# A change to a kernel

A Trainium2 kernel in raw Bass. Each change is traced through the code before it is run; then its result is given, and at the end why.

## The inputs

From the reference program:

~~~python
D_MODEL = 1024
BATCH = 1
SEQ = 256
DEPTH = 2
GRID_W = 64
N_Q_HEADS = 8
N_KV_HEADS = 2
HEAD_DIM = 64
Q_BLOCK = 128
ROPE_THETA = 10000.0
ATTN_WIDTH = N_Q_HEADS * HEAD_DIM
KV_WIDTH = N_KV_HEADS * HEAD_DIM
SGU_GROUPS = 8
SGU_WIDTH = 512
SGU_GROUP_DIM = SGU_WIDTH // SGU_GROUPS
SGU_CHUNK = 128
Q_END = ATTN_WIDTH
K_END = Q_END + KV_WIDTH
V_END = K_END + KV_WIDTH
Z_END = V_END + 2 * SGU_WIDTH
GA_END = Z_END + D_MODEL
IN_COLS = GA_END + D_MODEL
N_EXPERTS = 64
TOP_K = 8
N_GROUPS = 8
TOPK_GROUPS = 4
EXPERT_FF = 256
SHARED_FF = 256
ROUTED_SCALE = 2.5
MOE_BLOCK = 128
ALPHA = (2 * DEPTH) ** 0.25
BETA = (8 * DEPTH) ** -0.25
D_A = D_MODEL // 2
HEAD_A = 64
N_HEADS_A = D_A // HEAD_A
LORA_DECAY = 64
LORA_ICLR = 64
LORA_GATE = 128
N_DIR = 2
C_RWKV = 3 * D_A + N_DIR * LORA_DECAY + N_DIR * LORA_ICLR + LORA_GATE
RWKV_SPLITS = [D_A, 2 * D_A, 3 * D_A, 3 * D_A + N_DIR * LORA_DECAY,
               3 * D_A + N_DIR * LORA_DECAY + N_DIR * LORA_ICLR]
def setup_inputs(seed=0):
    out = dict(first_inputs(seed))
    for name, value in second_inputs(seed + 1).items():
        if name != "x":
            out[name + "_2"] = value
    return out
def setup_inputs(seed=0):
    import zlib
    import numpy as np
    out = dict(_drawn_inputs(seed))
    spreads = {}
    factors = {'q_scale': 8.0,
     'k_scale': 8.0,
     'sgu_ln_g': 7.632,
     'sgu_ln_b': 8.0,
     'b_spatial': 8.0,
     'norm_ffn1_2': 3.84,
     'k_k_2': 27.564,
     'ln_x_g_2': 24.168,
     'ln_x_b_2': 20.463,
     'q_gain_2': 5.321,
     'k_gain_2': 5.486,
     'subln_g_2': 14.353,
     'norm_ffn2_2': 5.274}
    for name, (base, spread) in spreads.items():
        noise = np.random.default_rng([zlib.crc32(name.encode()), seed]).standard_normal(out[name].shape)
        drawn = base * np.exp(spread * noise) if base else spread * noise
        out[name] = __import__('jax').numpy.asarray(drawn.astype(out[name].dtype))
    for name, factor in factors.items():
        out[name] = (out[name] * factor).astype(out[name].dtype)
    return out
~~~

## The kernel

This version passes the check below. Parts that the changes do not touch are left out, as marked.

~~~python
import math
from contextlib import ExitStack
import numpy as np
import concourse.bass as bass
from concourse import mybir
from concourse.alu_op_type import AluOpType as ALU
ACT = mybir.ActivationFunctionType
F32 = mybir.dt.float32
F32R = mybir.dt.float32r
AX = mybir.AxisListType.X
P = 128
D = 1024
S = 256
DT = D // P
MT = S // P
DEPTH = 2
BANK = 512
# ... lines 18 to 26 left out
E, TOPK, NG, PG, KEEP_G = 64, 8, 8, 8, 4
OCT = 8
FF = 256
# ... lines 30 to 43 left out
CH = 64
# ... lines 45 to 47 left out
CAP = 64
STATIC = E // 2
SPILL = S * TOPK // (CAP + 1)
SPILL_COLS = 32
PAIRS = STATIC + SPILL_COLS // 2
TURN_COLS = E + SPILL_COLS
A_SLOTS, A_W = 4, 4096
B_SLOTS, B_W = 4, 2048
# ... lines 56 to 68 left out
    def take(self, key, bank):
        assert key not in self.uses, key
        self.uses[key] = (bank, self.count[bank])
        self.count[bank] += 1
    def claim(self, pe, key):
        b, n = self.uses[key]
        assert self.claims[b] == n, key
        self.claims[b] += 1
        if n:
            pe.wait_ge(self.freed[b], n)
        return self.t[b]
    def fill(self, ins, key):
        ins.then_inc(self.filled[self.uses[key][0]], 1)
    def read(self, eng, key):
        b, n = self.uses[key]
        eng.wait_ge(self.filled[b], n + 1)
        return self.t[b]
    def free(self, ins, key):
        ins.then_inc(self.freed[self.uses[key][0]], 1)
    def evacuated(self, eng, key):
        b, n = self.uses[key]
        eng.wait_ge(self.freed[b], n + 1)
# ... lines 91 to 100 left out
class Splits:
# ... lines 102 to 108 left out
    def part(self, name, arena, at, lo, n):
        view = arena[:, lo:lo + n]
        self.twin(view, name, at + 4 * lo)
        return view
# ... lines 113 to 124 left out
    def value(self, ap):
        return self(ap).bitcast(F32)
def first_block(nc, a, x_tok, consts):
    with ExitStack() as ctx:
        def sb(name, shape):
            return ctx.enter_context(nc.sbuf_tensor("f_" + name, shape, F32))
        parts_of = Splits(nc, ctx, "f_")
        def sem(name):
            return ctx.enter_context(nc.semaphore("f_" + name))
        ident, cosr, sinr, jlt = consts["ident"], consts["cos"], consts["sin"], consts["jlt"]
# ... lines 135 to 137 left out
        ARENA = 16384
        arena_at = nc.sbuf_base
        arena = sb("arena", [P, ARENA])
        chosen = ctx.enter_context(nc.sbuf_tensor("f_chosen", [P, SPILL_COLS], mybir.dt.int32))
        lnp = sb("lnp", [P, 2, D])
        gate_b = sb("gate_b", [P, D])
        silu_g = sb("silu_g", [P, 2, BANK])
        hid = parts_of.buffer("hid", [P, 2, BANK])
# ... lines 146 to 159 left out
        def part(n):
            at[0] += n
            assert at[0] <= ARENA, at
            return arena[:, at[0] - n:at[0]]
        tmp = part(2560)
        p_tok = part(MT * TOKC).rearrange("p (m c) -> p m c", m=MT)
        gates = part(2 * DT * S).rearrange("p (t s) -> p t s", s=S)
        turned = part(2304)
        qT = part(4 * S).rearrange("p (t s) -> p t s", s=S)
        kT = part(KVH * S).rearrange("p (t s) -> p t s", s=S)
        wsT = part(SG * P).rearrange("p (g i) -> p g i", g=SG)
        oaT = part(4 * S).rearrange("p (t s) -> p t s", s=S)
        obT = wsT.rearrange("p g i -> p (g i)").rearrange("p (t s) -> p t s", s=S)
        qkr = turned[:, 0:MT * QKW].rearrange("p (m c) -> p m c", m=MT)
        kdup = turned[:, MT * QKW:MT * QKW + MT * 4 * HD * 2]
        kdup = kdup.rearrange("p (m c) -> p m c", m=MT)
        yT = turned[:, 0:DT * S].rearrange("p (t s) -> p t s", s=S)
        v_ln = p_tok[:, :, 0:SGU]
        u0, v0 = QKW + KVW, QKW + KVW + SGU
        prob = tmp[:, 0:1024].rearrange("p (b m s) -> p b m s", b=2, m=MT)
        probT = tmp[:, 1024:2048].rearrange("p (b t s) -> p b t s", b=2, t=MT)
# ... lines 181 to 194 stand in the diff
        pwT = arena[0:E, 10240:10240 + 2 * S]
        spill = arena[0:E, 11264:11264 + 4 + 3 * SPILL_COLS]
        iota_cap, iota_spill = consts["moe"][:, 0:CAP], consts["moe"][0:E, 64:96]
        earlier_e, row_of_e = consts["moe"][0:E, 96:160], consts["moe"][0:E, 160:161].broadcast_to([E, P])
        minus_cap, first_row = consts["moe"][0:E, 161:162].broadcast_to([E, P]), consts["moe"][:, 162:163]
        ones_sq, upto = one[:, :].broadcast_to([P, P]), consts["moe"][:, 168:296]
        ws_nat = hid[:, :, :].rearrange("p a b -> p (a b)").rearrange("p (g j) -> p g j", g=SG)
        sums = hid_high
        late_sums, late_part = [lnp[:, h, :].rearrange("p (b c) -> p b c", b=2) for h in range(2)]
        sgu_ln = silu_g
        s_go = sem("layer_cleared")
        names = ["a_slot0", "a_slot1", "a_slot2", "a_slot3", "b_slot0", "b_slot1", "b_slot2",
                 "b_slot3", "early_summed", "late_summed", "early_used", "late_used", "pool_steps", "cond_ready", "mod_ready",
# ... lines 208 to 214 stand in the diff
        cleared = range(min(nums), max(nums) + 1)
        assert len(cleared) == len(nums) and s_go.num not in cleared
        params_landed, ln1_landed, ln2_landed = sem("params_landed"), sem("ln1_landed"), sem("ln2_landed")
        a_landed = [each[f"a_slot{i}"] for i in range(A_SLOTS)]
        b_landed = [each[f"b_slot{i}"] for i in range(B_SLOTS)]
        early_summed, late_summed = each["early_summed"], each["late_summed"]
        early_used, late_used = each["early_used"], each["late_used"]
        pool_steps = each["pool_steps"]
        mod_ready, rotated = each["mod_ready"], each["rotated"]
        vln_ready, gated_ready, max_ready = each["vln_ready"], each["gated_ready"], each["max_ready"]
        prob_ready, merged, var_ready = each["prob_ready"], each["merged"], each["var_ready"]
        std_ready, x_ready, weights_ready = each["std_ready"], each["x_ready"], each["weights_ready"]
        dve_steps, x_high_ready, x_low_ready = each["dve_steps"], each["x_high_ready"], each["x_low_ready"]
# ... lines 228 to 234 stand in the diff
        arrived, cond_ready = each["arrived"], each["cond_ready"]
        rows_landed = each["rows_landed"]
        filled = [each[f"bank_filled{i}"] for i in range(8)]
        freed = [each[f"bank_freed{i}"] for i in range(8)]
        banks = Banks([ctx.enter_context(nc.psum_tensor(f"f_bank{i}", [P, BANK], F32)) for i in range(8)],
                      filled, freed)
# ... lines 241 to 278 left out
        banks.take("router", 2)
        for g in range(2):
            banks.take(("gate2", g), g)
# ... lines 282 to 303 stand in the diff
            return b % 3 == 2
        def statics(slots, first, n):
            return sum(1 for t in range(n % slots, n + 1, slots) if t < first or not spills((t - first) // 2))
# ... lines 307 to 323 left out
        last_use |= {a_wa: ("branch", DT - 1), a_wb: ("branch", DT - 1), a_out: ("out", 0, 1),
                     a_out + 1: ("out", 1, 1), a_shared: ("u", "shared")}
        def slotA(n):
            return ringA[:, n % A_SLOTS, :]
        def slotB(n):
            return ringB[:, n % B_SLOTS, :]
# ... lines 330 to 340 left out
        def leave(eng, l):
            eng.nop().then_inc(arrived, 1)
# ... lines 343 to 346 left out
        def _(sp):
            with sp.Fori(0, DEPTH) as l:
# ... lines 349 to 383 left out
                def gate_up_down(nA, nB, srcs):
                    gu = slotA(nA).rearrange("p (h k c) -> p h k c", h=2, k=DT)
# ... lines 386 to 389 left out
                    sp.dma_start(slotB(nB).rearrange("p (k c) -> p k c", k=2),
                                 srcs[2].rearrange("(k p) c -> p k c", p=P)
                                 ).then_inc(b_landed[nB % B_SLOTS], 16)
# ... lines 393 to 396 left out
                def gate_up(turn, e):
# ... lines 398 to 401 left out
                    for half, name in enumerate(("w_gate", "w_up")):
                        sp.dma_start(slotA(a_exp + turn)[:, half * 2048:(half + 1) * 2048],
                                     a[name][l, e].rearrange("(p k) c -> p (k c)", p=P)
                                     ).then_inc(a_landed[(a_exp + turn) % A_SLOTS], 16)
                def down_rows(turn, e):
                    if turn == B_SLOTS - 1:
                        sp.wait_ge(shared_done, 1)
                    elif turn >= B_SLOTS:
                        banks.read(sp, ("down", (turn - B_SLOTS) // 2, 1))
                    sp.dma_start(slotB(1 + turn), a["w_down"][l, e].rearrange("(p k) c -> p (k c)", p=P)
                                 ).then_inc(b_landed[(1 + turn) % B_SLOTS], 16)
# ... lines 413 to 424 left out
                sp.wait_ge(arrived, 4)
                sp.sem_clear(cleared)
                sp.nop().then_inc(s_go, 1)
        @block.gpsimd
        def _(pool):
            with pool.Fori(0, DEPTH) as l:
# ... lines 431 to 460 left out
                def fetch(dst, name, turn, landed):
                    i = turn - E
# ... lines 463 to 467 left out
                for b in filter(spills, range(PAIRS)):
                    banks.read(pool, ("up", b - 2))
# ... lines 470 to 474 left out
                    banks.read(pool, ("down", b - 2, 1))
                    for j in range(2):
                        n = 1 + 2 * b + j
                        fetch(slotB(n), "w_down", columns(b) + j, spill_b[spill_pairs(b) % 2 * 2 + j])
# ... lines 479 to 481 left out
        def _(pe):
            mm = nc.tensor.matmul
            turn = nc.tensor.transpose
            def landed(n):
                pe.wait_ge(a_landed[n % A_SLOTS], 32 * (n // A_SLOTS + 1))
            def to_features(name, src, n_banks):
                for b in range(n_banks):
                    ps = banks.claim(pe, (name, b))
                    for t in range(2):
                        for m in range(MT):
                            o = t * S + m * P
                            last = turn(ps[:, o:o + P], src[:, m, (2 * b + t) * P:(2 * b + t + 1) * P],
                                        ident[:, :])
                    banks.fill(last, (name, b))
            def gate_rows(name, first):
                for g in range(2):
                    ps = banks.claim(pe, (name, g))
                    for t in range(4):
                        j = first + 4 * g + t
                        last = mm(ps[:, t * P:(t + 1) * P], mod[:, j:j + 1].broadcast_to([P, P]),
                                  ident[:, :], start=True, stop=True)
                    banks.fill(last, (name, g))
            def hidden(ps, w):
                for t in range(2):
                    for k in range(DT):
# ... lines 507 to 528 stand in the diff
                    if spills(b):
                        o = spill_pairs(b)
                        pe.wait_ge(spill_a[o % 2 * 2 + j], l * (32 * n_spilled) + 32 * (o // 2 + 1))
                    else:
                        pe.wait_ge(a_landed[n % A_SLOTS], 32 * statics(A_SLOTS, a_exp, n))
                    gu.append(slotA(n).rearrange("p (h k c) -> p h k c", h=2, k=DT))
# ... lines 535 to 541 stand in the diff
                banks.evacuated(pe, ("hidT", b))
                wd = []
                for j in range(2):
# ... lines 545 to 548 left out
                    else:
                        pe.wait_ge(b_landed[n % B_SLOTS], 16 * statics(B_SLOTS, 1, n))
                    wd.append(slotB(n).rearrange("p (k c) -> p k c", k=2))
                for n in range(2):
                    ps = banks.claim(pe, ("down", b, n))
                    for k in range(2):
                        for j in range(2):
                            last = mm(ps[j * CAP:(j + 1) * CAP, :], hidT[:, k, j * CAP:(j + 1) * CAP],
                                      wd[j][:, k, n * 512:(n + 1) * 512], start=(k == 0), stop=(k == 1))
# ... lines 558 to 573 stand in the diff
            def add_to_tokens(b, n, m):
                if m == 0:
                    banks.evacuated(pe, ("down", b, n))
                    if n == 0:
                        banks.evacuated(pe, ("selT", b))
                for part in (y_high, y_low):
                    last = mm(banks.t[2 * m + n][:, :], parts_of(selT[:, b % 2, m * P:(m + 1) * P]),
                              parts_of(part[:, n, :]), start=False, stop=False, skip_group_check=True)
                return last
            pe.wait_ge(consts["landed"], consts["count"])
            pe.wait_ge(consts["x_landed"], 32)
            with pe.Fori(0, DEPTH) as l:
# ... lines 586 to 588 left out
                banks.fill(turn(ps[:, 0:ROWS], rows[:, :], ident[0:ROWS, 0:ROWS]), "cols")
# ... lines 590 to 719 left out
                for i in range(4):
                    m, half = i // 2, i % 2
                    ps = banks.claim(pe, ("x_tok", i))
                    for q in range(4):
                        last = turn(ps[:, q * P:(q + 1) * P], hT[:, 4 * half + q, m * P:(m + 1) * P], ident[:, :])
# ... lines 725 to 732 left out
                gate_rows("gate2", 5 * DT)
                landed(a_shared)
                shared = slotA(a_shared).rearrange("p (h k c) -> p h k c", h=2, k=DT)
                ps = banks.claim(pe, ("g", "shared"))
                banks.fill(hidden(ps, shared[:, 0]), ("g", "shared"))
# ... lines 738 to 743 left out
                for m in range(MT):
                    last = mm(ps[0:E, 2 * E:2 * E + 1], mask[:, m, :], one[:, :], start=(m == 0), stop=(m == MT - 1))
# ... lines 746 to 751 stand in the diff
                for n, src in enumerate((place_of, weight_of)):
                    for m in range(MT):
                        last = turn(ps[0:E, n * S + m * P:n * S + (m + 1) * P], src[:, m, 0:E], ident[:, :])
                banks.fill(last, "turned")
# ... lines 756 to 811 stand in the diff
        def _(act):
            f = nc.scalar.activation
# ... lines 814 to 816 left out
            def modulate(name, bank, shift, scale):
                ps = banks.read(act, (name, bank))
                for t in range(2):
                    j = 2 * bank + t
                    last = f(hT[:, j, :], ps[:, t * S:(t + 1) * S], ACT.Identity,
                             bias=mod[:, shift + j:shift + j + 1], scale=modp1[:, scale + j:scale + j + 1])
# ... lines 823 to 831 stand in the diff
                f(cond[:, :], cols[:, MODS + SG:ROWS], ACT.Silu).then_inc(cond_ready, 1)
                act.wait_ge(mod_ready, 1)
# ... lines 834 to 852 left out
                for h in range(QH + 1):
                    if 1 <= h <= 4:
                        take_gates(3 + h)
                    if h < QH:
# ... lines 857 to 860 left out
                        for m in range(MT):
                            last = f(prob[:, h % 2, m, :], ps[:, m * S:(m + 1) * S], ACT.Exp,
                                     bias=small[:, 104 + 2 * (h % 2) + m:105 + 2 * (h % 2) + m],
                                     scale=HD ** -0.5,
# ... lines 865 to 879 left out
                for i in range(4):
                    m, half = i // 2, i % 2
                    ps = banks.read(act, ("x_tok", i))
                    f(parts_of(x_high[:, m, :, half * 64:(half + 1) * 64]).rearrange("p k s -> p s k"),
# ... lines 884 to 893 stand in the diff
                        f(silu_t, ps[:, 0:FF], ACT.Silu).then_inc(silu_ready, 1)
# ... lines 895 to 911 stand in the diff
        def _(dve):
            v = nc.vector
# ... lines 914 to 917 left out
            with dve.Fori(0, DEPTH) as l:
                step = Chain(dve, dve_steps)
                def modulate(name, bank, shift, scale):
                    ps = banks.read(dve, (name, bank))
                    for t in range(2):
                        j = 2 * bank + t
                        last = ts(hT[:, j, :], ps[:, t * S:(t + 1) * S], modp1[:, scale + j:scale + j + 1],
                                  mod[:, shift + j:shift + j + 1], ALU.mult, ALU.add)
# ... lines 926 to 939 stand in the diff
                        banks.free(v.tensor_copy(gate_b[:, g * 512:(g + 1) * 512], ps[:, :]), (name, g))
                    for g in range(2):
                        banks.evacuated(dve, (name, g))
                def residual(ps, m, n, done):
                    t = tmp[:, 512 * n:512 * (n + 1)] if done is not None else \
                        silu_g[:, n, :]
# ... lines 946 to 953 left out
                def norm_x(n, landed, done):
# ... lines 955 to 964 left out
                    for m in range(MT):
                        last = ts(x_tok[:, m, :], x_tok[:, m, :], mv[:, m, 0:1], small[:, 64 + m:65 + m],
                                  ALU.subtract, ALU.mult)
# ... lines 968 to 1116 left out
                for i in range(4):
                    m, half = i // 2, i % 2
                    dve.wait_ge(x_high_ready, i + 1)
                    ps = banks.t[banks.uses[("x_tok", i)][0]]
                    high, low = [part[:, m, :, half * 64:(half + 1) * 64] for part in (x_high, x_low)]
                    last = tt(parts_of(low).rearrange("p k s -> p s k"), ps[:, :].rearrange("p (s k) -> p s k", k=DT),
                              parts_of.value(high).rearrange("p k s -> p s k"), ALU.subtract)
                    banks.free(last, ("x_tok", i))
                dve.nop().then_inc(x_low_ready, 4)
# ... lines 1126 to 1158 left out
                dve.nop().then_inc(mask_ready, 1)
# ... lines 1160 to 1162 left out
                v.scalar_tensor_tensor(weight_of[:, :, 0:E], tokens(r(4)), ROUTED_SCALE,
# ... lines 1164 to 1166 left out
                dve.nop().then_inc(places_ready, 1)
                for b in range(2):
                    select(b)
                count = ps[0:E, MT * E:MT * E + 1]
                step(ts(spill[:, 0:1], count, CAP + 0.5, None, ALU.is_gt))
                step(v.scalar_tensor_tensor(spill[:, 1:2], count, 2 * CAP + 0.5, spill[:, 0:1], ALU.is_gt, ALU.add))
                last = v.scalar_tensor_tensor(spill[:, 2:3], count, 3 * CAP + 0.5, spill[:, 1:2], ALU.is_gt, ALU.add)
# ... lines 1174 to 1179 stand in the diff
                banks.evacuated(dve, "before")
                step(ts(since, iota_spill, spill[:, 3:4], None, ALU.subtract))
# ... lines 1182 to 1192 stand in the diff
                                  ps[:, n * 64:(n + 1) * 64].rearrange("p (m e) -> p m e", m=MT))
# ... lines 1194 to 1221 stand in the diff
                    for n in range(2):
                        residual(banks.t[2 * m + n], m, n, None)
                norm_x(4, ln2_landed, 2)
                leave(dve, l)
def second_block(nc, a, x_tok, consts):
    with ExitStack() as ctx:
        def sb(name, shape):
            return ctx.enter_context(nc.sbuf_tensor("s_" + name, shape, F32))
        parts_of = Splits(nc, ctx, "s_")
        def sem(name):
            return ctx.enter_context(nc.semaphore("s_" + name))
        ident = consts["ident"]
# ... lines 1234 to 1243 left out
        ARENA = 29072
        arena_at = nc.sbuf_base
        arena = sb("arena", [P, ARENA])
# ... lines 1247 to 1267 left out
        def view(lo, n, dims=None, **kw):
            assert lo + n <= ARENA, (lo, n)
            ap = arena[:, lo:lo + n]
            return ap.rearrange(dims, **kw) if dims else ap
        ringB = parts_of.part("ringB", arena, arena_at, 0, B_SLOTS * B_W).rearrange("p (b c) -> p b c", b=B_SLOTS)
        silu_g = view(8192, 1024, "p (b c) -> p b c", b=2)
        hid = parts_of.part("hid", arena, arena_at, 9216, 1024).rearrange("p (b c) -> p b c", b=2)
# ... lines 1275 to 1331 left out
        each = {n: sem(n) for n in names}
# ... lines 1333 to 1336 left out
        b_landed = [each[f"b_slot{i}"] for i in range(B_SLOTS)]
# ... lines 1338 to 1348 left out
        merged, dve_steps, arrived = each["merged"], each["dve_steps"], each["arrived"]
# ... lines 1350 to 1352 left out
        banks = Banks([ctx.enter_context(nc.psum_tensor(f"s_bank{i}", [P, BANK], F32)) for i in range(8)],
                      filled, freed)
# ... lines 1355 to 1452 left out
        def slotB(n):
            return ringB[:, n % B_SLOTS, :].rearrange("p (k c) -> p k c", k=2)
# ... lines 1455 to 1457 left out
        def leave(eng, l):
            eng.nop().then_inc(arrived, 1)
            eng.wait_ge(s_go, l + 1)
        @block.sync
        def _(sp):
            with sp.Fori(0, DEPTH) as l:
# ... lines 1464 to 1472 left out
                def load_up(f, s):
# ... lines 1474 to 1476 left out
                    gu = slotA(n).rearrange("p (h k c) -> p h k c", h=2, k=DT)
# ... lines 1478 to 1481 left out
                def load_down(f, s):
# ... lines 1483 to 1485 left out
                    sp.dma_start(slotB(s), w[l, s * FF:(s + 1) * FF, :].rearrange("(k p) c -> p k c", p=P)
                                 ).then_inc(b_landed[s % B_SLOTS], 16)
# ... lines 1488 to 1519 left out
                sp.wait_ge(arrived, 4)
                sp.sem_clear(cleared)
                sp.nop().then_inc(s_go, 1)
# ... lines 1523 to 1545 left out
        def _(pe):
            mm = nc.tensor.matmul
            turn = nc.tensor.transpose
# ... lines 1549 to 1576 left out
            def ffn(f, l):
# ... lines 1578 to 1586 left out
                for s in range(STEPS + 1):
                    if s < STEPS:
                        n = ffn_first[f] + s
                        pe.wait_ge(lowA_ready, (f // 2) * STEPS + s + 1)
                        gu, gu_high = [w.rearrange("p (h k c) -> p h k c", h=2, k=DT)
# ... lines 1592 to 1596 left out
                    if s:
# ... lines 1598 to 1600 left out
                        wd = slotB(r)
# ... lines 1602 to 1875 left out
        def _(act):
# ... lines 1877 to 1882 left out
            def take(key, dst, view_, func=ACT.Copy, **kw):
                banks.free(f(dst, view_(banks.read(act, key)), func, **kw), key)
            def split_up(k, s):
# ... lines 1886 to 1889 left out
                f(parts_of(highA[:, s % 2, :]), slotA(n), ACT.Copy).then_inc(highA_ready, 1)
            def split_down(k, s):
                fills = s // B_SLOTS + 1 + (k // 2) * ((STEPS - 1 - s % B_SLOTS) // B_SLOTS + 1)
                act.wait_ge(b_landed[s % B_SLOTS], 16 * fills)
                if s >= 2:
                    act.wait_ge(down_done, (k // 2) * (STEPS - 1) + s - 1)
                f(parts_of(highB[:, s % 2, :]), ringB[:, s % B_SLOTS, :], ACT.Copy).then_inc(highB_ready, 1)
            def norm(k, at):
# ... lines 1898 to 1908 left out
                for b in range(2):
                    key = ("xT", k, b)
                    ps = banks.read(act, key)
                    for t in range(2):
                        j = 2 * b + t
                        last = f(hT[:, j, :], ps[:, t * S:(t + 1) * S], ACT.Copy, scale=cols[:, at + j:at + j + 1])
                        if k != 1:
                            last = f(parts_of(hT_high[:, j, :]), ps[:, t * S:(t + 1) * S], ACT.Copy,
                                     scale=cols[:, at + j:at + j + 1])
# ... lines 1918 to 1926 left out
            with act.Fori(0, DEPTH) as l:
# ... lines 1928 to 1972 left out
                for d in range(2):
# ... lines 1974 to 1987 left out
                    f(Bt, cs.rearrange("p (t s) -> p t s", s=S), ACT.Exp, scale=DECAY).then_inc(exps_ready, 1)
# ... lines 1989 to 2019 left out
        def _(dve):
# ... lines 2021 to 2027 left out
            with dve.Fori(0, DEPTH) as l:
# ... lines 2029 to 2034 left out
                def variance(out, in_, scale, eps):
                    ts(out, in_, scale, eps, ALU.mult, ALU.add).then_inc(var_ready, 1)
                def norm(k, at):
# ... lines 2038 to 2058 left out
                    if k != 1:
                        for b in range(4):
                            banks.evacuated(dve, ("xT", k, b))
                            two = slice(2 * b, 2 * b + 2)
                            tt(parts_of(hT[:, two, :]), hT[:, two, :], parts_of.value(hT_high[:, two, :]),
                               ALU.subtract).then_inc(hT_split, 1)
                def split_up(k, s):
                    w = slotA(ffn_first[k] + s)
                    dve.wait_ge(highA_ready, (k // 2) * STEPS + s + 1)
                    tt(parts_of(w), w, parts_of.value(highA[:, s % 2, :]), ALU.subtract).then_inc(lowA_ready, 1)
                def split_down(k, s):
                    w = ringB[:, s % B_SLOTS, :]
                    dve.wait_ge(highB_ready, (k // 2) * STEPS + s + 1)
                    tt(parts_of(w), w, parts_of.value(highB[:, s % 2, :]), ALU.subtract).then_inc(lowB_ready, 1)
                def ffn(k):
# ... lines 2074 to 2094 left out
                    dve.nop().then_inc(x_ready, 1)
# ... lines 2096 to 2194 left out
                for d in range(2):
# ... lines 2196 to 2208 left out
                    tt(ce, cs, sw, ALU.subtract).then_inc(cum_ready, 1)
# ... lines 2210 to 2227 left out
                    for duo in range(2):
# ... lines 2229 to 2260 left out
                        for q in range(2):
# ... lines 2262 to 2266 left out
                            dve.nop().then_inc(inv_ready, 1)
# ... lines 2268 to 2272 left out
                    for n, c in enumerate(scan_order[d]):
                        o, m = (c % 2) * CH, c // 2
                        part = slice(o, o + CH)
                        if n == 0:
                            v.tensor_copy(SA[part, m, :], SA0[part, m, :]).then_inc(sa_ready, 1)
                        else:
# ... lines 2279 to 2282 left out
                            dve.nop().then_inc(sa_ready, 1)
# ... lines 2284 to 2331 left out
                dve.nop().then_inc(oa_ready, 1)
# ... lines 2333 to 2354 left out
                dve.nop().then_inc(x_ready, 1)
# ... lines 2356 to 2364 left out
            "ident": sb("ident", [P, P]),
# ... lines 2366 to 2447 left out
~~~

## The check

Each version is built for the chip and then run in the instruction-level simulator with its race detector on. The run must end, and the outputs must be finite and agree with the reference within bounds. A version can fail by a data race, a semaphore race, a deadlock, NaN or inf, wrong values, a read of memory that it has not written, or a refusal by the build. The simulator fills memory that was never written with NaN and refuses most reads of bytes that still belong to an earlier tile.

## Change 1, to the kernel above

~~~diff
--- before.py
+++ after.py
@@ -181,14 +181,14 @@
         router = tmp[:, 0:9 * MT * E].rearrange("p (n c) -> p n c", n=9)
         place_of = arena[:, 1152:1152 + MT * TURN_COLS].rearrange("p (m e) -> p m e", m=MT)
         weight_of = arena[:, 1344:1344 + MT * TURN_COLS].rearrange("p (m e) -> p m e", m=MT)
-        weight_col = arena[:, 1536:1537]
+        weight_col = arena[:, 1536:1538]
         silu_t = arena[:, 1600:1856]
         h_tok = arena[:, 1856:2112].rearrange("p (k q) -> p k q", k=2)
         hidT = arena[:, 2112:2368].rearrange("p (k s) -> p k s", k=2)
         x_high = parts_of.part("x_high", arena, arena_at, 2560, 2048).rearrange("p (m k q) -> p m k q", m=MT, k=DT)
         x_low = parts_of.part("x_low", arena, arena_at, 4608, 2048).rearrange("p (m k q) -> p m k q", m=MT, k=DT)
-        picked = arena[:, 6656:8704].rearrange("p (b k s) -> p b k s", b=2, k=DT)
-        sel = parts_of.part("sel", arena, arena_at, 8704, 1024).rearrange("p (b m s) -> p b m s", b=4, m=MT)
+        picked = arena[:, 12288:16384].rearrange("p (g k s) -> p g k s", g=2, k=DT)
+        sel = parts_of.part("sel", arena, arena_at, 6656, 1536).rearrange("p (g m s) -> p g m s", g=3, m=MT)
         selT = parts_of.part("selT", arena, arena_at, 9728, 512).rearrange("p (b s) -> p b s", b=2)
         y_high = parts_of.part("y_high", arena, arena_at, 10240, 1024).rearrange("p (n c) -> p n c", n=2)
         y_low = parts_of.part("y_low", arena, arena_at, 11264, 1024).rearrange("p (n c) -> p n c", n=2)
@@ -208,7 +208,7 @@
                  "rotated", "vln_ready", "gated_ready", "max_ready", "prob_ready", "merged", "var_ready",
                  "std_ready", "x_ready", "weights_ready", "dve_steps", "rows_landed", "x_high_ready", "x_low_ready",
                  "mask_ready", "places_ready", "spilled", "columns_ready", "chosen_ready", "shared_hidden", "shared_done", "sel_ready",
-                 "silu_ready", "h_ready", "y_high_ready", "routed_done", "arrived"]
+                 "silu_ready", "y_high_ready", "routed_done", "arrived"]
         names += [f"bank_filled{i}" for i in range(8)] + [f"bank_freed{i}" for i in range(8)]
         each = {n: sem(n) for n in names}
         nums = [s.num for s in each.values()]
@@ -228,7 +228,7 @@
         mask_ready, places_ready, spilled = each["mask_ready"], each["places_ready"], each["spilled"]
         columns_ready, chosen_ready = each["columns_ready"], each["chosen_ready"]
         shared_hidden, shared_done, sel_ready = each["shared_hidden"], each["shared_done"], each["sel_ready"]
-        silu_ready, h_ready = each["silu_ready"], each["h_ready"]
+        silu_ready = each["silu_ready"]
         y_high_ready, routed_done = each["y_high_ready"], each["routed_done"]
         spill_a, spill_b = [[sem(f"spill_{r}{j}") for j in range(4)] for r in "ab"]
         n_spilled = SPILL_COLS // 4
@@ -282,22 +282,21 @@
         banks.take(("g", "shared"), 4)
         banks.take("places", 6)
         banks.take(("u", "shared"), 5)
+        for q in range(4):
+            banks.take(("pick", 0, q), (3, 7, 6, 2)[q])
         banks.take("turned", 7)
         banks.take("before", 6)
         banks.take("spill", 7)
         for n in range(4):
             banks.take(("y", n), n)
-        for b in range(2):
-            for half in range(2):
-                banks.take(("pick", b, half), 5)
+        def picks(b):
+            return [(b // 2 + 1, 2 * (b % 2) + h) for h in range(2)] if b // 2 + 1 < PAIRS // 2 else []
         for b in range(PAIRS):
             banks.take(("up", b), 4)
+            banks.take(("hidT", b), 4)
             banks.take(("selT", b), 5)
-            if b + 2 < PAIRS:
-                banks.take(("pick", b + 2, 0), 5)
-            banks.take(("hidT", b), 5)
-            if b + 2 < PAIRS:
-                banks.take(("pick", b + 2, 1), 5)
+            for g, q in picks(b):
+                banks.take(("pick", g, q), 5)
             for n in range(2):
                 banks.take(("down", b, n), 6 + n)
         def spills(b):
@@ -507,22 +506,22 @@
                         last = mm(ps[:, t * S:(t + 1) * S], w[:, k, t * P:(t + 1) * P], hT[:, k, :],
                                   start=(k == 0), stop=(k == DT - 1))
                 return last
-            def pick(b, half):
-                ps = banks.claim(pe, ("pick", b, half))
-                if half == 0:
-                    pe.wait_ge(sel_ready, b + 1)
-                for q in range(4):
-                    k = 4 * half + q
+            def pick(g, q):
+                ps = banks.claim(pe, ("pick", g, q))
+                if q == 0:
+                    pe.wait_ge(sel_ready, 2 * g + 2)
+                for h in range(2):
                     for m in range(MT):
                         for x, part in enumerate((x_high, x_low)):
-                            last = mm(ps[:, q * P:(q + 1) * P], parts_of(part[:, m, k, :]),
-                                      parts_of(sel[:, b % 4, m, :]), start=(m == 0 and x == 0),
+                            last = mm(ps[:, h * S:(h + 1) * S], parts_of(part[:, m, 2 * q + h, :]),
+                                      parts_of(sel[:, g % 3, m, :]), start=(m == 0 and x == 0),
                                       stop=(m == MT - 1 and x == 1))
-                banks.fill(last, ("pick", b, half))
+                banks.fill(last, ("pick", g, q))
             def up(b):
                 ps = banks.claim(pe, ("up", b))
-                for half in range(2):
-                    banks.evacuated(pe, ("pick", b, half))
+                if b % 2 == 0:
+                    for q in range(4):
+                        banks.evacuated(pe, ("pick", b // 2, q))
                 gu = []
                 for j in range(2):
                     n = a_exp + 2 * b + j
@@ -535,7 +534,7 @@
                 for k in range(DT):
                     for j in range(2):
                         last = mm(ps[j * CAP:(j + 1) * CAP, :].rearrange("p (h c) -> p h c", h=2),
-                                  picked[:, b % 2, k, j * CAP:(j + 1) * CAP], gu[j][:, :, k, :],
+                                  picked[:, b // 2 % 2, k, (2 * (b % 2) + j) * CAP:(2 * (b % 2) + j + 1) * CAP], gu[j][:, :, k, :],
                                   start=(k == 0), stop=(k == DT - 1))
                 banks.fill(last, ("up", b))
             def down(b):
@@ -558,16 +557,16 @@
                     banks.fill(last, ("down", b, n))
             def turn_selection(b):
                 ps = banks.claim(pe, ("selT", b))
-                for m in range(MT):
-                    turn(ps[:, m * P:(m + 1) * P], parts_of.value(sel[:, b % 4, m, :]), ident[:, :])
+                mine = [parts_of.value(sel[:, b // 2 % 3, m, (b % 2) * P:(b % 2 + 1) * P]) for m in range(MT)]
+                for m in range(MT):
+                    turn(ps[:, m * P:(m + 1) * P], mine[m], ident[:, :])
                 c = columns(b)
                 for m in range(MT):
-                    last = mm(ps[:, S:S + 2], parts_of.value(sel[:, b % 4, m, :]), weight_of[:, m, c:c + 2],
+                    last = mm(ps[:, S:S + 2], mine[m], weight_of[:, m, c:c + 2],
                               start=(m == 0), stop=(m == MT - 1))
                 banks.fill(last, ("selT", b))
             def turn_hidden(b):
                 ps = banks.claim(pe, ("hidT", b))
-                pe.wait_ge(h_ready, b + 1)
                 for k in range(2):
                     last = turn(ps[:, k * P:(k + 1) * P], h_tok[:, k, :], ident[:, :])
                 banks.fill(last, ("hidT", b))
@@ -746,6 +745,10 @@
                 banks.fill(last, "places")
                 ps = banks.claim(pe, ("u", "shared"))
                 banks.fill(hidden(ps, shared[:, 1]), ("u", "shared"))
+                for lo_hi in (x_high_ready, x_low_ready):
+                    pe.wait_ge(lo_hi, 4)
+                for q in range(4):
+                    pick(0, q)
                 pe.wait_ge(places_ready, 1)
                 pe.wait_ge(weights_ready, 1)
                 ps = banks.claim(pe, "turned")
@@ -756,56 +759,45 @@
                 pe.wait_ge(spilled, 1)
                 ps = banks.claim(pe, "before")
                 banks.fill(mm(ps[0:E, 0:1], earlier_e, spill[:, 2:3], start=True, stop=True), "before")
-                for half in range(2):
-                    for lo_hi in (x_high_ready, x_low_ready):
-                        if half == 0:
-                            pe.wait_ge(lo_hi, 4)
-                    pick(0, half)
-                banks.evacuated(pe, "turned")
-                pe.wait_ge(columns_ready, 1)
-                ps = banks.claim(pe, "spill")
-                one_of, counts = spill[:, 4:4 + SPILL_COLS], spill[:, 4 + SPILL_COLS:4 + 2 * SPILL_COLS]
-                for m in range(MT):
-                    o = m * SPILL_COLS
-                    mm(ps[:, o:o + SPILL_COLS], pwT[:, m * P:(m + 1) * P], one_of, start=True, stop=False)
-                    mm(ps[:, o:o + SPILL_COLS], minus_cap, counts, start=False, stop=True)
-                for m in range(MT):
-                    o = (2 + m) * SPILL_COLS
-                    mm(ps[:, o:o + SPILL_COLS], pwT[:, S + m * P:S + (m + 1) * P], one_of, start=True, stop=True)
-                banks.fill(mm(ps[:, 4 * SPILL_COLS:5 * SPILL_COLS], row_of_e, one_of, start=True, stop=True), "spill")
-                for half in range(2):
-                    pick(1, half)
-                pe.wait_ge(b_landed[0], 16)
-                pe.wait_ge(shared_hidden, 1)
-                wd = slotB(0).rearrange("p (k c) -> p k c", k=2)
-                for m in range(MT):
+                def shared_down(m):
+                    wd = slotB(0).rearrange("p (k c) -> p k c", k=2)
                     for n in range(2):
                         ps = banks.claim(pe, ("y", 2 * m + n))
                         for k in range(2):
                             o = k * S + m * P
                             last = mm(ps[:, :], hid[:, 0, o:o + P], wd[:, k, n * 512:(n + 1) * 512],
                                       start=(k == 0), stop=False, skip_group_check=True)
-                last.then_inc(shared_done, 1)
+                    return last
+                pe.wait_ge(b_landed[0], 16)
+                pe.wait_ge(shared_hidden, 1)
+                shared_down(0)
+                banks.evacuated(pe, "turned")
+                pe.wait_ge(columns_ready, 1)
+                ps = banks.claim(pe, "spill")
+                one_of, counts = spill[:, 4:4 + SPILL_COLS], spill[:, 4 + SPILL_COLS:4 + 2 * SPILL_COLS]
+                for m in range(MT):
+                    o = m * SPILL_COLS
+                    mm(ps[:, o:o + SPILL_COLS], pwT[:, m * P:(m + 1) * P], one_of, start=True, stop=False)
+                    mm(ps[:, o:o + SPILL_COLS], minus_cap, counts, start=False, stop=True)
+                for m in range(MT):
+                    o = (2 + m) * SPILL_COLS
+                    mm(ps[:, o:o + SPILL_COLS], pwT[:, S + m * P:S + (m + 1) * P], one_of, start=True, stop=True)
+                banks.fill(mm(ps[:, 4 * SPILL_COLS:5 * SPILL_COLS], row_of_e, one_of, start=True, stop=True), "spill")
+                shared_down(1).then_inc(shared_done, 1)
                 for b in range(PAIRS + 1):
                     if b < PAIRS:
                         up(b)
                     if b:
                         down(b - 1)
                     if b < PAIRS:
+                        turn_hidden(b)
                         turn_selection(b)
-                    if b:
-                        for m in range(MT):
-                            add_to_tokens(b - 1, 0, m)
-                    if b + 2 < PAIRS:
-                        pick(b + 2, 0)
-                    if b:
-                        last = add_to_tokens(b - 1, 1, 0)
-                    if b < PAIRS:
-                        turn_hidden(b)
-                    if b:
-                        last = add_to_tokens(b - 1, 1, 1)
-                    if b + 2 < PAIRS:
-                        pick(b + 2, 1)
+                    for h in range(2):
+                        if b:
+                            for m in range(MT):
+                                last = add_to_tokens(b - 1, h, m)
+                        if picks(b):
+                            pick(*picks(b)[h])
                 last.then_inc(routed_done, 1)
                 leave(pe, l)
         @block.scalar
@@ -823,9 +815,9 @@
                 banks.free(last, (name, bank))
             def take(key, dst, view, func=ACT.Copy):
                 banks.free(f(dst, view(banks.read(act, key)), func), key)
-            def take_picked(b, half):
-                take(("pick", b, half), picked[:, b % 2, 4 * half:4 * half + 4, :],
-                     lambda ps: ps[:, :].rearrange("p (k s) -> p k s", k=4))
+            def take_picked(g, q):
+                take(("pick", g, q), picked[:, g % 2, 2 * q:2 * q + 2, :],
+                     lambda ps: ps[:, :].rearrange("p (k s) -> p k s", k=2))
             with act.Fori(0, DEPTH) as l:
                 take("cols", cols[:, :], lambda ps: ps[:, 0:ROWS])
                 banks.evacuated(act, "cols")
@@ -884,10 +876,9 @@
                       ps[:, :].rearrange("p (s k) -> p s k", k=DT), ACT.Copy).then_inc(x_high_ready, 1)
                 take("router", router[:, 0, :], lambda ps: ps[:, 0:MT * E], ACT.Sigmoid)
                 take(("g", "shared"), silu_g[:, 0, :], lambda ps: ps[:, :], ACT.Silu)
+                for q in range(4):
+                    take_picked(0, q)
                 take("turned", pwT[:, :], lambda ps: ps[0:E, :])
-                for b in range(2):
-                    for half in range(2):
-                        take_picked(b, half)
                 for b in range(PAIRS + 1):
                     if b < PAIRS:
                         ps = banks.read(act, ("up", b))
@@ -895,17 +886,18 @@
                     if b:
                         for n in range(2):
                             ps = banks.read(act, ("down", b - 1, n))
-                            f(parts_of(y_high[:, n, :]), ps[:, :], ACT.Copy).then_inc(y_high_ready, 1)
+                            banks.evacuated(act, ("selT", b - 1))
+                            f(parts_of(y_high[:, n, :]), ps[:, :], ACT.Identity,
+                              scale=weight_col[:, (b - 1) % 2:(b - 1) % 2 + 1]).then_inc(y_high_ready, 1)
                     if b < PAIRS:
                         ps = banks.read(act, ("selT", b))
                         f(parts_of(selT[:, b % 2, :]), ps[:, 0:S], ACT.Copy)
                         for j in range(2):
                             o = j * CAP
-                            last = f(weight_col[o:o + CAP, :], ps[o:o + CAP, S + j:S + j + 1], ACT.Copy)
+                            last = f(weight_col[o:o + CAP, b % 2:b % 2 + 1], ps[o:o + CAP, S + j:S + j + 1], ACT.Copy)
                         banks.free(last, ("selT", b))
-                    if b + 2 < PAIRS:
-                        for half in range(2):
-                            take_picked(b + 2, half)
+                    for g, q in picks(b):
+                        take_picked(g, q)
                 roots(4, MT)
                 leave(act, l)
         @block.vector
@@ -926,14 +918,17 @@
                     banks.free(last, (name, bank))
                 def select(b):
                     c = columns(b)
-                    out = parts_of(sel[:, b % 4, :, :]).rearrange("p m (j s) -> p m j s", j=2)
+                    out = parts_of(sel[:, b // 2 % 3, :, (b % 2) * P:(b % 2 + 1) * P])
+                    out = out.rearrange("p m (j s) -> p m j s", j=2)
                     tt(out, spread(spread(iota_cap, 1, 2), 1, MT), spread(place_of[:, :, c:c + 2], 3, CAP),
                        ALU.is_equal).then_inc(sel_ready, 1)
                 def split_down(b, n):
                     dve.wait_ge(y_high_ready, 2 * b + n + 1)
                     ps = banks.t[6 + n]
-                    banks.free(tt(parts_of(y_low[:, n, :]), ps[:, :], parts_of.value(y_high[:, n, :]),
-                                  ALU.subtract), ("down", b, n))
+                    banks.evacuated(dve, ("selT", b))
+                    banks.free(v.scalar_tensor_tensor(parts_of(y_low[:, n, :]), ps[:, :], weight_col[:, b % 2:b % 2 + 1],
+                                                      parts_of.value(y_high[:, n, :]), ALU.mult, ALU.subtract),
+                               ("down", b, n))
                 def take_gate(name):
                     for g in range(2):
                         ps = banks.read(dve, (name, g))
@@ -1174,6 +1169,12 @@
                 banks.free(last, "places")
                 banks.evacuated(dve, "places")
                 dve.nop().then_inc(spilled, 1)
+                take_gate("gate2")
+                ps = banks.read(dve, ("u", "shared"))
+                banks.evacuated(dve, ("g", "shared"))
+                banks.free(tt(hid[:, 0, :], silu_g[:, 0, :], ps[:, :], ALU.mult), ("u", "shared"))
+                banks.evacuated(dve, ("u", "shared"))
+                dve.nop().then_inc(shared_hidden, 1)
                 ps = banks.read(dve, "before")
                 one_of, counts, since = [spill[:, 4 + n * SPILL_COLS:4 + (n + 1) * SPILL_COLS] for n in range(3)]
                 banks.free(v.tensor_copy(spill[:, 3:4], ps[0:E, 0:1]), "before")
@@ -1182,11 +1183,6 @@
                 step(ts(counts, since, -0.5, None, ALU.is_gt))
                 step(v.scalar_tensor_tensor(one_of, since, spill[:, 2:3], counts, ALU.is_lt, ALU.mult))
                 v.scalar_tensor_tensor(counts, since, 1.0, one_of, ALU.add, ALU.mult).then_inc(columns_ready, 1)
-                ps = banks.read(dve, ("u", "shared"))
-                banks.evacuated(dve, ("g", "shared"))
-                banks.free(tt(hid[:, 0, :], silu_g[:, 0, :], ps[:, :], ALU.mult), ("u", "shared"))
-                banks.evacuated(dve, ("u", "shared"))
-                dve.nop().then_inc(shared_hidden, 1)
                 ps = banks.read(dve, "spill")
                 for n, dst in enumerate((place_of, weight_of)):
                     v.tensor_copy(dst[:, :, E:TURN_COLS],
@@ -1194,28 +1190,24 @@
                 banks.free(ts(chosen[:, :], ps[:, 128:128 + SPILL_COLS], first_row[:, :], None, ALU.add), "spill")
                 banks.evacuated(dve, "spill")
                 dve.nop().then_inc(chosen_ready, 1)
-                select(2)
-                take_gate("gate2")
+                for b in range(2, 4):
+                    select(b)
                 for b in range(PAIRS + 1):
+                    if b < PAIRS:
+                        dve.wait_ge(silu_ready, b + 1)
+                        ps = banks.read(dve, ("up", b))
+                        last = tt(h_tok.rearrange("p k q -> p q k"), silu_t.rearrange("p (q k) -> p q k", k=2),
+                                  ps[:, FF:2 * FF].rearrange("p (q k) -> p q k", k=2), ALU.mult)
+                        banks.free(last, ("up", b))
                     if b:
                         split_down(b - 1, 0)
                     if b < PAIRS:
-                        dve.wait_ge(silu_ready, b + 1)
-                        banks.evacuated(dve, ("selT", b))
-                        ps = banks.read(dve, ("up", b))
-                        last = v.scalar_tensor_tensor(
-                            h_tok.rearrange("p k q -> p q k"), silu_t.rearrange("p (q k) -> p q k", k=2), weight_col,
-                            ps[:, FF:2 * FF].rearrange("p (q k) -> p q k", k=2), ALU.mult, ALU.mult)
-                        banks.free(last, ("up", b))
-                        banks.evacuated(dve, ("up", b))
-                        dve.nop().then_inc(h_ready, 1)
+                        ps = banks.read(dve, ("hidT", b))
+                        banks.free(v.tensor_copy(hidT, ps[:, 0:S].rearrange("p (k s) -> p k s", k=2)), ("hidT", b))
                     if b:
                         split_down(b - 1, 1)
-                    if b < PAIRS:
-                        ps = banks.read(dve, ("hidT", b))
-                        banks.free(v.tensor_copy(hidT, ps[:, 0:S].rearrange("p (k s) -> p k s", k=2)), ("hidT", b))
-                    if b + 3 < PAIRS:
-                        select(b + 3)
+                    if b + 4 < PAIRS:
+                        select(b + 4)
                 dve.wait_ge(routed_done, 1)
                 step(ts(first_row[:, :], first_row[:, :], float(E * P), None, ALU.add))
                 for m in range(MT):
~~~

### Trace

1. Hunks in order.
 - Arena views: `weight_col` gets two columns (1536:1538). `picked` moves to 12288:16384 as [g2,k8,s256], and `sel` to 6656:8192 as [g3,m2,s256].
 - Semaphores: `h_ready` removed.
 - Bank takes: `pick(0,q)` on banks 3,7,6,2. Later picks (two per pair) on bank 5. `hidT` moves from bank 5 to 4.
 - PE: `pick(g,q)` has 256 columns and waits `sel_ready >= 2g+2`. `up` and `turn_selection` get new indices, and `turn_hidden` loses its wait.
 - PE prologue: picks of group 0 before "turned"; the shared down projection is split around "spill". The loop is reordered.
 - ACT: `take_picked` by group, `y_high` scaled by `weight_col`.
 - DVE: `select`, `split_down` with the scale, `take_gate("gate2")` and the shared hidden moved up, loop reordered.

2. Space. `weight_of` is 1344 + 2*96 = 1536, so the columns 1536 and 1537 are free, and `silu_t` starts at 1600. `x_low` ends at 6656, where `sel` starts; 3*2*256 = 1536 ends at 8192, below `selT` at 9728. `picked` is 2*8*256 = 4096 and ends at 16384 = ARENA. `y_low` ends at 12288. No live MoE view overlaps. Older owners are `gates`, the tail of `turned`, `qT`, `kT`, `wsT`/`obT` and `oaT`. They feed the attention and spatial gating branches, whose results precede `x_tok` and the router. The first write of `picked` follows a filled pick, which PE issues after all of those matmuls. `sel` replaces gate storage at the same program point where the old `sel` did. The exact last reads are in left-out lines.

3. Semaphore block. Does removing a name break `assert len(cleared) == len(nums)`? Names are allocated consecutively from the list, so range and count both shrink by one.

4. Bank order, since `claim` asserts it. Bank 5: takes are u-shared, selT(0), pick(1,0), pick(1,1), selT(1), pick(1,2), pick(1,3). PE claims selT(b), then `pick(*picks(b)[0])`, then `[1]`: same order. PAIRS = 32+16 = 48; `picks(45)` gives g=23, q=2,3; `picks(46)` gives [] because 24 < 24 is false. Bank 4: g-shared, up(b), hidT(b); PE issues up, then turn_hidden. Bank 6: places, pick(0,2), before, down(.,0). Bank 7: pick(0,1), turned, spill, down(.,1). Banks 2 and 3: pick, then y. All match.

5. Prologue, for a cycle. PE after u-shared: pick(0,0) waits `sel_ready >= 2`, met by DVE `select(0)`, `select(1)`, which come before any DVE wait on "before". pick(0,2) needs places freed; DVE frees it right after the count comparisons. pick(0,3) needs the router bank, freed by ACT earlier. ACT takes the four picks and then "turned", the order in which PE fills them. "turned" needs bank 7 freed by pick(0,1). No circular wait.

6. The moved shared part. DVE after `spilled`: gate2 (filled by PE long before), then u-shared with `evacuated(dve, ("g","shared"))`, then `shared_hidden`. PE has filled "before" first, then waits `b_landed[0]` and `shared_hidden`; y0 and y1 need gate2 freed, which `take_gate` does ahead of `shared_hidden`. DVE then processes "before" and raises `columns_ready`, which PE awaits. y2 and y3 need pick(0,3) and pick(0,0) freed by ACT. `shared_done` now hangs on the last matmul of m=1; MATMULs complete in program order, so m=0 is covered too. SP's turn 3 waits for it, and PE needs no later slot before it. Closed.

7. Is `h_tok` still ordered without `h_ready`? `turn_hidden(b)` claims bank 4 after up(b), so it waits for `banks.free(last, ("up", b))`, attached to the very instruction that writes `h_tok`. The next write waits for up(b+1) filled, behind turn_hidden(b) on PE. ACT's `silu_t` rewrite for b+1 also needs up(b+1), whose claim needs hidT(b) freed by DVE after its read. The ACT read of the bank precedes DVE through `silu_ready`.

8. SBUF `hidT`: down(b-1) reads it in PE trip b, before turn_hidden(b); DVE overwrites it only once hidT(b) is filled. `down` retains `evacuated(pe, ("hidT", b))`. Good order.

9. `sel` reuse. DVE trip b writes group b//2+2, slot modulo 3, evicting group b//2-1. For b=2: select(6) evicts group 0, last read by turn_selection(1) in PE trip 1. DVE had waited for hidT(2), filled in PE trip 2, later. Middle b=20: select(24), group 12, slot 0 evicts group 9, last read by turn_selection(19); hidT(20) is later. Last b=43: select(47). Filling: pick(1,0) needs 4, and select(2), select(3) run before the loop; pick(2,0) in trip 2 needs 6, raised in DVE trips 0 and 1; pick(23,0) in trip 44 needs 48, raised in trip 43. select(2) uses spill columns after `evacuated(dve, "spill")`, and `weight_of` for turn_selection(2) is covered by sel_ready 4.

10. `picked` reuse. Trip 2 writes group 2 into slot 0; its last reader is up(1), before pick(2,0) on PE. up(4) waits for all four evacuations of group 2; up(5) inherits them. Indices: PSUM h*256 goes to k = 2q+h; column (2*(b%2)+j)*64 equals (b%2)*128 + j*64 in `sel`. They agree. In each pick bank the second start flag clears bits only after the first half has finished, so data stays.

11. `weight_col`. ACT writes column b%2 in trip b and reads (b-1)%2, after `evacuated(act, ("selT", b-1))`, so the read-after-write has a semaphore. Could trip b+2 overwrite what DVE still reads? selT(b+2) follows down(b+1) on PE, whose claims need down(b,0) and down(b,1) freed by `split_down`. Closed. Both 64-row halves are written, so nothing reads NaN.

12. Arithmetic: scaling the rows of the down product equals scaling `h_tok`. `y_low` = w*ps - y_high on DVE, one PSUM tensor input, one SBUF tensor and a [P,1] scalar at the same start partition: legal. The ACT Identity form with a [P,1] scale is legal too; the Trainium skill's ScalarE page on activation LUTs allows such a pointer scale. No weight is applied twice, since the old multiply is gone.

13. `y_high`/`y_low` reuse: rewritten after down(b-1,n) filled, which follows add_to_tokens(b-2,n) on PE; the DVE read is covered by the down bank's free. selT slot b%2: rewriting at b waits for selT(b) filled, while add_to_tokens(b-3) was the slot's earlier... correction in the next step.

14. Slot b%2 previously held b-2, read by add_to_tokens(b-2) in PE trip b-1, before turn_selection(b) in trip b. It holds.

15. Loop deadlock, trip b: up(b) → ACT silu → DVE h_tok → turn_hidden. down(b-1) → ACT y_high → DVE split(0), hidT copy, split(1), select. add_to_tokens(h=1) needs split(1), which needs hidT(b), already issued. pick h=1 needs bank 5 freed by ACT, which waits on nothing later. In trip 48 only down, adds and splits remain.

16. Weighing: no fault found. The riskiest access is the `h_tok` read without its own semaphore, closed by `banks.free(last, ("up", b))` with hidT now on bank 4. Next is three-slot `sel`, closed by the hidT read before `select(b + 4)`. Left-out arena users are the residual risk. The version should pass.

Verdict before the run: it passes the check (chance of passing: 88 in 100).

### Result

The version passed the check. It also gave the right result on a Trainium2 chip.

## Why change 1 passed

A near version failed with a data race:

~~~text
RaceCondition: Single-core race (core 0)
READ(f_arena) without proper synchronization with prior op WRITE(f_arena) which is Activation instruction #444, but this READ is only synchronized with Activation instructions through #442.
Prior Instruction I-6453 : ACT Activation out=[dt.float32@f_arena_set+1536:[[16384, 64], [1, 1]]] in=[dt.float32@f_bank5_set+256:[[512, 64], [1, 1]], 0, 1, 0] func=ActivationFunctionType.Copy 
[cut]
~~~

From that version to this one:

~~~diff
--- before.py
+++ after.py
@@ -887,4 +887,5 @@
                         for n in range(2):
                             ps = banks.read(act, ("down", b - 1, n))
+                            banks.evacuated(act, ("selT", b - 1))
                             f(parts_of(y_high[:, n, :]), ps[:, :], ACT.Identity,
                               scale=weight_col[:, (b - 1) % 2:(b - 1) % 2 + 1]).then_inc(y_high_ready, 1)
~~~

The most delicate spot is `weight_col`, which ACT now both writes and reads. In trip b-1 two ACT copies fill column (b-1)%2 from `selT(b-1)`. In trip b ACT reads that column as the `scale` of the `y_high` instruction. The replaced code had no such pair: its reader was DVE's `h_tok` instruction, behind `banks.evacuated(dve, ("selT", b))`.

The line that keeps it right is `banks.evacuated(act, ("selT", b - 1))`. It waits for the free attached to the second copy, j = 1. The near version differs only by lacking it. Its message names the prior write: ACT `Copy`, 64 partitions, `f_arena` +1536, from `f_bank5` +256. That is the j = 0 copy for an even pair. The reader is cut off; it is likely the ACT `Identity`, since DVE's `split_down` has its own wait.

The deciding rule comes from the message, since order on one queue did not count as synchronisation. The Trainium skill's VectorE page on perf modes agrees: a ScalarE accumulator output used as the next operation's scale was read stale without a semaphore. It also says one intervening DVE operation removed the staleness, and here other ACT work usually intervenes. Harm to the near version on a chip is therefore unsettled, not run.

Overwriting is safe too: `selT(b+2)` follows `down(b+1)`, whose banks DVE frees after reading the column.

The trace in hindsight. Step 11 decided it: it quoted the ACT wait on `selT(b-1)` that the near version lacks, and closed the overwrite of what DVE still reads as well. Step 16 nevertheless called the `h_tok` read the riskiest access.

One false clause: step 13's "add_to_tokens(b-3) was the slot's earlier"; slot b%2 of `selT` held pair b-2, read in PE trip b-1, as step 14 corrected. Recounts agree: 48 pairs, `sel` ending at 8192, `picked` at 16384, select(24) evicting group 9, and 48 increments for pick(23,0).

Step 2 rested on left-out lines for the older arena owners, and step 9 on the left-out `columns`. The result settles the arena doubt for the simulator's race check, and the chip run also gave right values.

To carry over. When a change makes an engine read, as a per-partition scalar, a value that the same engine wrote earlier, look for a wait on the completion of that write; program order on the queue is not enough. Check the overwrite by the next use of the same column as well.
